# A change to a kernel

A Trainium2 kernel in Tile. Each change is traced through the code before it is run; then its result is given, and at the end why.

## The inputs

From the reference program:

~~~python
D_MODEL = 1024
BATCH = 1
SEQ = 2048
DEPTH = 1
D_MIX = D_MODEL
ATTN_WIDTH = D_MIX // 2
SSM_WIDTH = D_MIX - ATTN_WIDTH
QK_NOPE_DIM = 128
QK_ROPE_DIM = 64
V_HEAD_DIM = 128
N_ATTN_HEADS = ATTN_WIDTH // V_HEAD_DIM
Q_RANK = D_MODEL // 4
KV_RANK = D_MODEL // 8
ROPE_THETA = 10000.0
Q_BLOCK = 128
SSM_GROUP_CH = 16
SSM_GROUPS = SSM_WIDTH // SSM_GROUP_CH
SSM_STATE = 64
DT_MIN = 1e-3
DT_MAX = 1e-1
EPS = 1e-6
SPLITS = (Q_RANK, KV_RANK, QK_ROPE_DIM, ATTN_WIDTH, SSM_WIDTH, SSM_WIDTH)
D_IN = sum(SPLITS)
kernel_name = "hymba_mla_s5_sandwich_encoder"
_drawn_inputs = setup_inputs
def setup_inputs(seed: int = 0) -> dict:
    key = jax.random.key(seed)
    ks = jax.random.split(key, 24)
    f32 = jnp.float32
    L, G, P, H = DEPTH, SSM_GROUPS, SSM_STATE, SSM_GROUP_CH
    def nrm(k, shape, std):
        return jax.random.normal(k, shape, f32) * std
    def gain(k, n):
        return 1.0 + 0.05 * jax.random.normal(k, (L, n), f32)
    x = jax.random.normal(ks[0], (BATCH, SEQ, D_MODEL), f32)
    inc = jax.random.randint(ks[1], (BATCH, SEQ), 1, 3, dtype=jnp.int32)
    positions = jnp.cumsum(inc, axis=1, dtype=jnp.int32) - 1
    n_idx = jnp.arange(P, dtype=f32)
    lam_re = -0.5 + 0.01 * jax.random.normal(ks[2], (L, 2, G, P), f32)
    lam_im = math.pi * n_idx + 0.01 * jax.random.normal(ks[3], (L, 2, G, P), f32)
    log_dt = jax.random.uniform(ks[4], (L, 2, G), f32, math.log(DT_MIN), math.log(DT_MAX))
    return {
        "x": x,
        "positions": positions,
        "pre_norm_g": gain(ks[5], D_MODEL),
        "w_in": nrm(ks[6], (L, D_MODEL, D_IN), D_MODEL ** -0.5),
        "q_norm_g": gain(ks[7], Q_RANK),
        "w_uq": nrm(ks[8], (L, Q_RANK, N_ATTN_HEADS * (QK_NOPE_DIM + QK_ROPE_DIM)), Q_RANK ** -0.5),
        "kv_norm_g": gain(ks[9], KV_RANK),
        "w_ukv": nrm(ks[10], (L, KV_RANK, N_ATTN_HEADS * (QK_NOPE_DIM + V_HEAD_DIM)), KV_RANK ** -0.5),
        "attn_out_g": gain(ks[11], ATTN_WIDTH),
        "s5_lam_re": lam_re,
        "s5_lam_im": lam_im,
        "s5_log_dt": log_dt,
        "s5_b_re": nrm(ks[12], (L, 2, G, P, H), (2.0 * H) ** -0.5),
        "s5_b_im": nrm(ks[13], (L, 2, G, P, H), (2.0 * H) ** -0.5),
        "s5_c_re": nrm(ks[14], (L, 2, G, H, P), (2.0 * P) ** -0.5),
        "s5_c_im": nrm(ks[15], (L, 2, G, H, P), (2.0 * P) ** -0.5),
        "s5_d": nrm(ks[16], (L, SSM_WIDTH), 1.0),
        "w_glu": nrm(ks[17], (L, SSM_WIDTH, SSM_WIDTH), SSM_WIDTH ** -0.5),
        "b_glu": nrm(ks[18], (L, SSM_WIDTH), 0.02),
        "ssm_out_g": gain(ks[19], SSM_WIDTH),
        "w_out": nrm(ks[20], (L, D_MIX, D_MODEL), D_MIX ** -0.5),
        "post_norm_g": gain(ks[21], D_MODEL),
    }
def setup_inputs(seed=0):
    import zlib
    import numpy as np
    out = dict(_drawn_inputs(seed))
    spreads = {}
    factors = {'s5_lam_re': 200.0,
     'b_glu': 8.0,
     'ssm_out_g': 9.221,
     'q_norm_g': 4.24,
     'attn_out_g': 4.163,
     's5_log_dt': 22.216,
     's5_b_re': 29.328,
     's5_b_im': 29.008,
     's5_c_re': 29.104,
     's5_c_im': 29.056,
     's5_lam_im': 8.0}
    for name, (base, spread) in spreads.items():
        noise = np.random.default_rng([zlib.crc32(name.encode()), seed]).standard_normal(out[name].shape)
        drawn = base * np.exp(spread * noise) if base else spread * noise
        out[name] = __import__('jax').numpy.asarray(drawn.astype(out[name].dtype))
    for name, factor in factors.items():
        out[name] = (out[name] * factor).astype(out[name].dtype)
    return out
~~~

## The kernel

This version passes the check below. Parts that the changes do not touch are left out, as marked.

~~~python
import math
from contextlib import ExitStack
import numpy as np
import concourse.bass as bass
import concourse.tile as tile
from concourse import mybir
from concourse.masks import make_identity
from concourse._compat import with_exitstack
F32 = mybir.dt.float32
F32R = mybir.dt.float32r
BF16 = mybir.dt.bfloat16
I32 = mybir.dt.int32
AF = mybir.ActivationFunctionType
ALU = mybir.AluOpType
AX = mybir.AxisListType
PSUM = bass.MemoryType.PSUM
DRAM = bass.MemoryType.DRAM
P = 128
SEQ = 2048
DM = 1024
KD = DM // P
NT = SEQ // P
NH = 4
QR = 256
ROPE = 64
HALF = ROPE // 2
NZ = 448
NG = 32
GH = 16
T = 16
EPS = 1e-6
SCALE = (128 + 64) ** -0.5
MAGIC = 1.5 * 2.0 ** 23
TWO_PI = 2.0 * math.pi
# ... lines 35 to 40 left out
GELU_C = math.sqrt(2.0 / math.pi)
GELU_A = 0.044715
BUDGET = 1560
MANUAL = {mybir.EngineType.PE, mybir.EngineType.Activation, mybir.EngineType.DVE, mybir.EngineType.Pool, mybir.EngineType.SP}
def f32(a):
    return a.bitcast(F32)
class Metered:
    def __init__(self, eng):
        self.eng, self.n = eng, 0
    def __getattr__(self, name):
        f = getattr(self.eng, name)
        def call(out, *a, **k):
            self.n += 60 + math.prod(out.shape[1:])
            return f(out, *a, **k)
        return call
class Scratch:
    def __init__(self, pool, shape, tag):
        self.pool, self.shape, self.tag = pool, list(shape), tag
    def __call__(self):
        n = math.prod(self.shape[1:])
        t = self.pool.tile([P, 32 if n <= 32 else 512], F32, tag=self.tag, name=self.tag)[:, :n]
        return t.rearrange("p (a b) -> p a b", b=self.shape[2]) if len(self.shape) == 3 else t
def reduce_angle(eng, sc, out, ang):
    k = sc()
    eng.tensor_scalar(k, ang, 1.0 / TWO_PI, MAGIC, ALU.mult, ALU.add)
    eng.tensor_scalar(k, k, MAGIC, None, ALU.subtract)
    yield
    eng.scalar_tensor_tensor(out, k, -PI_1, ang, ALU.mult, ALU.add)
    for c in (PI_2, PI_3, PI_4):
        yield
        eng.scalar_tensor_tensor(out, k, -c, out, ALU.mult, ALU.add)
    yield
def sincos(eng, sc, sin_out, cos_out, r):
# ... lines 74 to 80 left out
    yield
    s2 = sc()
    eng.scalar_tensor_tensor(s2, a, 1.0, r, ALU.add, ALU.mult)
    c = [(-1.0) ** n / math.factorial(2 * n) for n in range(1, 8)]
    eng.tensor_scalar(a, z, c[6], None, ALU.mult)
# ... lines 86 to 88 left out
    yield
    eng.scalar_tensor_tensor(sin_out, a, 1.0, s2, ALU.add, ALU.mult)
    yield
    eng.scalar_tensor_tensor(cos_out, s2, -0.5, s2, ALU.mult, ALU.mult)
    eng.tensor_scalar(cos_out, cos_out, 1.0, None, ALU.add)
    yield
def exp_of(eng, sc, pool, out, x):
# ... lines 96 to 107 left out
    e = pool.tile(sc.shape, I32, tag="expi", name="expi")
# ... lines 109 to 112 left out
def bc(ap, dims):
    return ap.to_broadcast(dims)
@with_exitstack
def tile_hymba(ctx, tc, x, pos, inv_freq, pre_g, w_in, q_g, w_uqT, w_uqr, kv_g, w_ukT, w_uv, attn_g,
# ... lines 117 to 120 left out
    V, A, G, PE, SP = nc.vector, nc.scalar, nc.gpsimd, nc.tensor, nc.sync
    xv = x.rearrange("(c s) d -> s c d", s=NT)
    ov = out.rearrange("(c s) d -> s c d", s=NT)
    dram = ctx.enter_context(tc.tile_pool(name="dram", bufs=1, space=DRAM))
    con = ctx.enter_context(tc.tile_pool(name="con", bufs=1))
    sm = ctx.enter_context(tc.tile_pool(name="sm", bufs=4))
    u_d = dram.tile([P, NT, 512], F32, tag="u_d", name="u_d")
    g_d = dram.tile([NT, P, 1024], F32, tag="g_d", name="g_d")
    z_d = dram.tile([NT, P, NZ], F32, tag="z_d", name="z_d")
    o_d = dram.tile([NT, P, 512], F32, tag="o_d", name="o_d")
    y_d = dram.tile([P, NT, 512], F32, tag="y_d", name="y_d")
    k_d = dram.tile([NG, GH, 33, GH], F32, tag="k_d", name="k_d")
    ident = con.tile([P, P], F32, tag="ident", name="ident")
    make_identity(nc, ident)
    nhalf = con.tile([P, 2], F32, tag="nhalf", name="nhalf")
    G.memset(nhalf, -0.5)
    kvg = con.tile([P, 1], F32, tag="kvg", name="kvg")
    kvgs = con.tile([P, 1], F32, tag="kvgs", name="kvgs")
    qg = con.tile([P, 2], F32, tag="qg", name="qg")
    qgs = con.tile([P, 2], F32, tag="qgs", name="qgs")
    preg = con.tile([P, KD], F32, tag="preg", name="preg")
    SP.dma_start(preg, pre_g)
    def small_consts():
        SP.dma_start(kvg, kv_g)
        V.tensor_scalar(kvgs, kvg, SCALE, None, ALU.mult)
        SP.dma_start(qg, q_g)
        V.tensor_scalar(qgs, qg, SCALE, None, ALU.mult)
    def rsqrt_of(ss, n, scale, eps=EPS):
        v = sm.tile([P, n], F32, tag=f"rv{n}", name="rv")
        r = sm.tile([P, n], F32, tag=f"rr{n}", name="rr")
        V.tensor_scalar(v, ss, scale, eps, ALU.mult, ALU.add)
        G.tensor_tensor(r, v, nhalf[:, :n], ALU.pow)
        return r
    def split(hi, lo, src, scale=None):
        if scale is None:
            A.activation(hi, src, AF.Copy)
            V.tensor_tensor(lo, src, f32(hi), ALU.subtract)
        else:
            A.activation(hi, src, AF.Copy, scale=scale)
            V.scalar_tensor_tensor(lo, src, scale, f32(hi), ALU.mult, ALU.subtract)
    def mm3(ps, ahi, alo, bhi, blo, first, last):
        PE.matmul(ps, ahi, bhi, start=first, stop=False)
        PE.matmul(ps, ahi, blo, start=False, stop=False)
        PE.matmul(ps, alo, bhi, start=False, stop=last)
    midp = ctx.enter_context(tc.tile_pool(name="mid", bufs=1, side="right"))
    ropec = midp.tile([P, NT, HALF], F32, tag="ropec", name="ropec")
    ropes = midp.tile([P, NT, 2, HALF], F32, tag="ropes", name="ropes")
# ... lines 168 to 173 left out
    tab_d = dram.tile([P, NG // 4, 4 * n_tab], F32, tag="tab_d", name="tab_d")
    def cmul3(eng2, out_ap, a1, b1, a2, b2, dims, tmp):
        V.tensor_tensor(out_ap, a1, b1, ALU.mult)
        eng2.tensor_tensor(tmp, a2, b2, ALU.mult)
        V.tensor_tensor(out_ap, out_ap, tmp, ALU.add)
    def build(vt, tmp, q_r, q_i, c1, c2, eng2):
        d = [P, 2, T, GH]
        v4 = vt.rearrange("p a (s h) -> p a s h", h=GH)
        t4 = tmp.rearrange("p a (s h) -> p a s h", h=GH)
        def q4(q):
            return bc(q.unsqueeze(1).unsqueeze(3), d)
        def c4(c):
            return bc(c.unsqueeze(2), d)
        cmul3(eng2, v4, q4(q_r), c4(c1), q4(q_i), c4(c2), d, t4)
    ph1, ph1a, ph1b, ph1g = ExitStack(), ExitStack(), ExitStack(), ExitStack()
    def pool(st, name, bufs, **kw):
        return st.enter_context(tc.tile_pool(name=name, bufs=bufs, reuse_waits="tile", **kw))
# ... lines 191 to 203 left out
    BLK = [("z", 0, NZ), ("u", 960, 512), ("ga", 448, 512), ("gs", 1472, 512)]
    wh, wl = {}, {}
    def load_raw(nm, c0, n, k):
        ring, tag = (stg, "st") if k % 4 == 3 else (s5t, "sc")
        raw = ring.tile([P, 512], F32, tag=tag, name=f"raw_{nm}{k}")
        SP.dma_start(raw[:, :n], w_in[k * P:(k + 1) * P, c0:c0 + n])
        return raw
    def split_w(nm, n, k, raw):
        if nm not in wh:
            wh[nm] = wp[nm].tile([P, KD, n], F32R, tag=f"wh_{nm}", name=f"wh_{nm}")
            wl[nm] = wp[nm].tile([P, KD, n], F32R, tag=f"wl_{nm}", name=f"wl_{nm}")
        split(wh[nm][:, k, :], wl[nm][:, k, :], raw[:, :n], preg[:, k:k + 1])
    def load_w(nm, c0, n, ks=range(KD)):
        for k in ks:
            split_w(nm, n, k, load_raw(nm, c0, n, k))
    def load_x(s):
        xt = xp.tile([P, DM], F32, tag="xt", name=f"xt{s}")
        SP.dma_start(xt, xv[s])
        return xt
    def norm_x(xt):
        junk = jp.tile([P, DM], BF16, tag="junk", name="junk")
        ss = sm.tile([P, 1], F32, tag="ss", name="ss")
        A.activation(junk, xt, AF.Square, accum_out=ss)
        r = rsqrt_of(ss, 1, 1.0 / DM)
        V.tensor_scalar(xt, xt, r, None, ALU.mult)
    def turn(xt):
        hh = hp.tile([P, KD, P], F32R, tag="hh", name="hh")
        hl = hp.tile([P, KD, P], F32R, tag="hl", name="hl")
        pts = []
        for j in range(2):
            pt = psT.tile([P, 4, P], F32, tag="pt", name="pt")
            for k in range(4):
                PE.transpose(pt[:, k, :], xt[:, (4 * j + k) * P:(4 * j + k + 1) * P], ident)
            pts.append(pt)
        for j in range(2):
            split(hh[:, 4 * j:4 * j + 4, :], hl[:, 4 * j:4 * j + 4, :], pts[j])
        return hh, hl
    def gemm(nm, n, hh, hl):
        ps = psZ.tile([P, 512], F32, tag="z", name=f"z_{nm}")
        for k in range(KD):
            mm3(ps[:, :n], hh[:, k, :], hl[:, k, :], wh[nm][:, k, :], wl[nm][:, k, :], k == 0, k == KD - 1)
        return ps
    def do_z(s, hh, hl):
        ps = gemm("z", NZ, hh, hl)
        z = stg.tile([P, 512], F32, tag="st", name="zst")
        A.activation(z[:, :NZ], ps[:, :NZ], AF.Copy)
        junk = jp.tile([P, DM], BF16, tag="junk", name="junk")
        ss = sm.tile([P, 2], F32, tag="ss2", name="ss2")
        A.activation(junk[:, :256], z[:, 0:256], AF.Square, accum_out=ss[:, 0:1])
        A.activation(junk[:, 256:384], z[:, 256:384], AF.Square, accum_out=ss[:, 1:2])
        v = sm.tile([P, 2], F32, tag="rv2", name="rv")
        r = sm.tile([P, 2], F32, tag="rr2", name="rr")
# ... lines 256 to 261 left out
    def do_u(s, hh, hl):
        ps = gemm("u", 512, hh, hl)
        st = stg.tile([P, 512], F32, tag="st", name="ust")
        A.activation(st, ps, AF.Copy)
        A.dma_start(u_d[:, s, :], st)
    def do_gate(s, nm, c, hh, hl):
        ps = gemm(nm, 512, hh, hl)
        t = stg.tile([P, 512], F32, tag="tt", name="tt", bufs=2)
        A.activation(t, ps, AF.Tanh, scale=0.5)
        st = stg.tile([P, 512], F32, tag="st", name="gst")
        V.scalar_tensor_tensor(st, t, 1.0, ps, ALU.add, ALU.mult)
        G.dma_start(g_d[s, :, c:c + 512], st)
    VM = Metered(V)
    def rope_tables():
        pi = s5p.tile([P, NT], I32, tag="pi", name="pi")
        pf = s5p.tile([P, NT], F32, tag="pf", name="pf")
        SP.dma_start(pi, pos)
        V.tensor_copy(pf, pi)
        inv = s5p.tile([P, HALF], F32, tag="inv", name="inv")
# ... lines 281 to 288 left out
    def s5_params():
        e = VM
        sc = Scratch(s5t, [P, NG], "scs")
        def new(tag, m=1):
            return s5p.tile([P, NG] + ([m] if m > 1 else []), F32, tag=tag, name=tag)
        def store(nm, ap):
            o, m = F[nm]
            G.dma_start(tab_d[:, :, o:o + 4 * m], ap.rearrange("p (q g) m -> p q (g m)", g=4))
        def neg(src, m):
            t_ = Scratch(s5t, [P, NG, m], "sc")()
            e.tensor_scalar(t_, src, -1.0, None, ALU.mult)
            return t_
# ... lines 301 to 303 left out
        for d in range(2):
            SP.dma_start(ld[64 * d:64 * d + 64, :], bc(log_dt[d:d + 1, :], [64, NG]))
        e.tensor_scalar(lr, lr, -1e-4, None, ALU.min)
        dt, a, b, r1, rT = new("dt"), new("pa"), new("pb"), new("r1"), new("rT")
# ... lines 308 to 347 left out
        while n < T:
            d = [P, NG, n]
            pr, pi_ = bc(wr[:, :, n:n + 1], d), bc(wi[:, :, n:n + 1], d)
            sr, si = wr[:, :, 1:n + 1], wi[:, :, 1:n + 1]
# ... lines 352 to 361 left out
            yield
        sg = Scratch(s5t, [P, NG, GH], "sc")
        for nm, w in (("qr", wr), ("qi", wi)):
            q = sg()
# ... lines 366 to 374 left out
        idx = s5p.tile([P, 16], F32, tag="idx", name="idx")
        G.iota(idx, [[1, 16]], base=0, channel_multiplier=0, allow_small_or_imprecise_dtypes=True)
        ep_r, ep_i = new("epr"), new("epi")
        for nm, src, m in (("b", phi, 16), ("a", ph16, 8)):
            d3 = [P, NG, m]
            sp = Scratch(s5t, d3, "sc")
            hi, lo = new("hi" + nm), new("lo" + nm)
# ... lines 382 to 398 left out
            if nm == "b":
                store("bs", so)
                store("bc", co)
            else:
                store("aa3", so)
                store("aa2", co)
# ... lines 405 to 407 left out
        br, bi = new("br", GH), new("bi", GH)
        d = [P, NG, GH]
        def cm(orr, oi, ar, ai, xr_, xi_):
            ar, ai = bc(ar.unsqueeze(2), d), bc(ai.unsqueeze(2), d)
# ... lines 412 to 442 left out
        pc = psK.tile([P, 512], F32, tag="k", name="pc")
        rawn = neg(rawi, GH)
        yield from wait_steps(1)
        for g in range(NG):
            o = pc[0:GH, g * GH:(g + 1) * GH]
            PE.matmul(o, br[:, g, :], rawr[:, g, :], start=True, stop=False)
            PE.matmul(o, bi[:, g, :], rawn[:, g, :], start=False, stop=True)
        dsk = s5p.tile([GH, NG], F32, tag="dsk", name="dsk")
        SP.dma_start(dsk, s5_d)
        yield from wait_steps(2)
        cst = sg()
        d16 = [GH, NG, GH]
        e.tensor_tensor(cst[0:GH], bc(dsk.unsqueeze(2), d16), bc(ident[0:GH, 0:GH].unsqueeze(1), d16), ALU.mult)
        e.tensor_tensor(cst[0:GH], cst[0:GH], pc[0:GH, :].rearrange("p (g h) -> p g h", g=NG), ALU.add)
        G.dma_start(k_d[:, :, 16, :].rearrange("g i h -> i g h"), cst[0:GH])
        yield
# ... lines 459 to 464 left out
    def tables():
        yield from rope_tables()
        yield from s5_params()
    gen = tables()
    def wait_steps(n):
        for _ in range(n):
            VM.n += BUDGET
            yield
    def step():
        VM.n -= BUDGET
        while VM.n < 0 and next(gen, "end") != "end":
            pass
    def blocks(ss, hs):
        for f in (lambda s, h: do_z(s, *h), lambda s, h: do_u(s, *h),
                  lambda s, h: do_gate(s, "ga", 0, *h), lambda s, h: do_gate(s, "gs", 512, *h)):
            for s, h in zip(ss, hs):
                f(s, h)
                yield
    def absorbed():
        uq = [s5t.tile([P, 512], F32, tag="sc", name=f"uqT{j}") for j in range(2)]
        ukT = s5t.tile([P, 512], F32, tag="sc", name="ukT")
# ... lines 486 to 490 left out
        for k in range(2):
            pw = psZ.tile([P, 512], F32, tag="z", name="pw")
# ... lines 493 to 497 left out
        raw = stg.tile([P, 2, 256], F32, tag="st", name="rawq")
# ... lines 499 to 513 left out
    for s in range(0, NT, 2):
        last = s + 2 == NT
        nxt = []
        blk = blocks((s, s + 1), hs)
        for n in range(4 if last else 8):
            next(blk)
            if s == 0 and n == 0:
                hs.append(turn(xs[1]))
                load_w(*BLK[1])
                small_consts()
            if not last and n == 0:
                xs = [load_x(s + 2), load_x(s + 3)]
            if s == 0 and n in (1, 3):
                load_w(*BLK[2 + n // 2])
            if not last and n in (1, 2):
                norm_x(xs[n - 1])
            if n >= 6:
# ... lines 531 to 538 left out
    kT_h = kp.tile([P, SEQ], F32R, tag="kT_h", name="kT_h")
    kT_l = kp.tile([P, SEQ], F32R, tag="kT_l", name="kT_l")
    kn_h = kp.tile([P, NT, P], F32R, tag="kn_h", name="kn_h")
    kn_l = kp.tile([P, NT, P], F32R, tag="kn_l", name="kn_l")
    krS = kp.tile([P, SEQ], F32R, tag="krS", name="krS")
    wuv = kp.tile([P, 512], F32, tag="wuv", name="wuv")
    def keys(q):
        t4 = slice(4 * q, 4 * q + 4)
        c = slice(q * 512, q * 512 + 512)
        zk = stg.tile([P, 4, P], F32, tag="st", name="zk")
        zr = stg.tile([P, 4, 2, HALF], F32, tag="st", name="zr")
# ... lines 550 to 552 left out
        kr2 = stg.tile([P, 4, 2, ROPE], F32, tag="st", name="kr2")
        kab = stg.tile([P, 2, 4, 2, HALF], F32, tag="tt", name="kab", bufs=2)
# ... lines 555 to 561 left out
        pt = psT.tile([P, 512], F32, tag="pt", name="ptk")
        pr = psZ.tile([P, 512], F32, tag="z", name="ptr")
# ... lines 564 to 572 left out
    def qprep(b, ps_pool, tg):
        qo = [None] * NH
        zq = qt_p.tile([P, 2, QR], F32, tag="zq", name="zq")
        SP.dma_start(zq, z_d[2 * b:2 * b + 2, :, 0:QR].rearrange("s c d -> c s d"))
        yield
        pt = ps_pool.tile([P, 512], F32, tag=tg, name="ptq")
        for k in range(2):
            for t in range(2):
                PE.transpose(pt[:, k * 256 + t * P:k * 256 + (t + 1) * P], zq[:, t, k * P:(k + 1) * P], ident)
        zh = qt_p.tile([P, 2, 256], F32R, tag="zh", name="zh")
        zl = qt_p.tile([P, 2, 256], F32R, tag="zl", name="zl")
        zhf, zlf = (z.rearrange("p a b -> p (a b)") for z in (zh, zl))
        A.activation(zhf, pt, AF.Copy)
        yield
        V.tensor_tensor(zlf, pt, f32(zhf), ALU.subtract)
        yield
        qd = []
        def nope(h):
            qo[h] = qp.tile([P, 4, 256], F32R, tag="qo", name=f"qo{b}_{h}")
            ps = ps_pool.tile([P, 512], F32, tag=tg, name="psq")[:, 0:256]
            w = slice(h * P, (h + 1) * P)
            for k in range(2):
                mm3(ps, wab_h[:, k, w], wab_l[:, k, w], zh[:, k, :], zl[:, k, :], k == 0, k == 1)
            A.activation(qo[h][:, 0, :], ps, AF.Copy, scale=kvgs)
            yield
            V.scalar_tensor_tensor(qo[h][:, 1, :], ps, kvgs, f32(qo[h][:, 0, :]), ALU.mult, ALU.subtract)
            yield
        def rope(t):
            s = 2 * b + t
            ps = ps_pool.tile([P, 512], F32, tag=tg, name="psr")
            w = slice(t * P, (t + 1) * P)
            for k in range(2):
                mm3(ps[:, 0:256], zh[:, k, w], zl[:, k, w], wqr_h[:, k, :], wqr_l[:, k, :], k == 0, k == 1)
            yield
            pv = ps[:, 0:256].rearrange("p (h a b) -> p h a b", h=NH, a=2)
            d = [P, NH, 2, HALF]
            ta = qt_p.tile(d, F32, tag="ta", name="ta")
            tb = qt_p.tile(d, F32, tag="tb", name="tb")
            V.tensor_tensor(ta, pv, bc(ropec[:, s, :].unsqueeze(1).unsqueeze(1), d), ALU.mult)
            V.tensor_tensor(tb, pv[:, :, ::-1, :], bc(ropes[:, s, :, :].unsqueeze(1), d), ALU.mult)
            q2 = qt_p.tile([P, NH, 2, ROPE], F32, tag="qd", name="qd", bufs=2)
            d2 = [P, NH, 2, ROPE]
            G.tensor_tensor(q2, bc(ta.rearrange("p h a b -> p h (a b)").unsqueeze(2), d2),
                            bc(tb.rearrange("p h a b -> p h (a b)").unsqueeze(2), d2), ALU.add)
            qd.append(q2)
            yield
        def rope_turn(t):
            pt = ps_pool.tile([P, NH, P], F32, tag=tg, name="ptr2")
            for h in range(NH):
                PE.transpose(pt[:, h, :], qd[t][:, h].rearrange("p a b -> p (a b)"), ident)
            w = slice(t * P, (t + 1) * P)
            for h in range(NH):
                A.activation(qo[h][:, 2, w], pt[:, h, :], AF.Copy)
            yield
            for h in range(NH):
                V.tensor_tensor(qo[h][:, 3, w], pt[:, h, :], f32(qo[h][:, 2, w]), ALU.subtract)
            yield
        for p_ in (nope(0), nope(1), rope(0), rope(1), nope(2), nope(3), rope_turn(0), rope_turn(1)):
            yield from p_
        return qo
    def both(*gens):
        out, live = [None] * len(gens), list(range(len(gens)))
        while live:
            for i in list(live):
                try:
                    next(gens[i])
                except StopIteration as e:
                    out[i] = e.value
                    live.remove(i)
        return out
    def run(g, n):
        for _ in range(n):
            next(g)
# ... lines 646 to 660 left out
    qp = pool(ph2, "qp", 6)
    ep = pool(ph2, "ep", 13)
    pp = pool(ph2, "pp", 2)
    op = pool(ph2, "op", 2)
    qt_p = pool(ph2q, "qt", 1)
    wab_h = qt_p.tile([P, 2, 512], F32R, tag="wab_h", name="wab_h")
    wab_l = qt_p.tile([P, 2, 512], F32R, tag="wab_l", name="wab_l")
    wqr_h = qt_p.tile([P, 2, 256], F32R, tag="wqr_h", name="wqr_h")
    wqr_l = qt_p.tile([P, 2, 256], F32R, tag="wqr_l", name="wqr_l")
    run(ab, 1)
    q0 = qprep(0, psZ, "z")
    next(q0)
    next(blk)
    run(ks[1], 1)
    run(ks[2], 1)
    run(ks[3], 1)
    V.tensor_scalar(wuv, wuv, kvg, None, ALU.mult)
    run(ab, 1)
    run(q0, 1)
    next(blk)
    run(q0, 1)
    run(ks[2], 1)
    run(ks[3], 1)
    run(q0, 2)
    run(q0, 2)
    run(q0, 2)
    run(ks[3], 1)
    qo0 = []
    def q0run():
        qo0.append((yield from q0))
    both(q0run())
    ph1.close()
    s1 = pool(s5x, "s1", 1, side="right")
    s2 = pool(s5x, "s2", 1, side="right")
    psS = pool(ph2, "psS", 2, space=PSUM)
    psP = pool(ph2, "psP", 2, space=PSUM)
    psA = pool(ph2, "psA", 1, space=PSUM)
    psQ = pool(ph2, "psQ", 1, space=PSUM)
    psM = pool(ph2, "psM", 2, space=PSUM)
    Gt = [s1.tile([P, 258], F32, tag=f"G{i}", name=f"G{i}") for i in range(2)]
    Xm = [s1.tile([P, 2, P], F32, tag=f"X{i}", name=f"X{i}") for i in range(2)]
    Bm = [s1.tile([P, 4, 2, 32], F32, tag=f"Bm{i}", name=f"Bm{i}") for i in range(2)]
    for t_ in Gt + Xm + Bm:
        G.memset(t_, 0.0)
    mask01 = s1.tile([P, 2, P], F32, tag="mask01", name="mask01")
    G.memset(mask01, 1.0)
    G.memset(mask01[0:64, :, P - 1:P], 0.0)
    G.memset(mask01[64:P, :, 0:1], 0.0)
    S5 = {}
    def s5_load(q):
        tb = s1.tile([P, 4 * n_tab], F32, tag="tab", name=f"tab{q}", bufs=2)
        SP.dma_start(tb, tab_d[:, q, :])
        def fld(nm, n=1):
            o, m = F[nm]
            ap = tb[:, o:o + 4 * m * n]
            return ap.rearrange("p (r g m) -> p g r m", r=n, g=4) if n > 1 else ap.rearrange("p (g m) -> p g m", g=4)
        f = dict(qr=fld("qr"), qi=fld("qi"), bt=fld("bt0", 3), bb=fld("br", 2), ct=fld("ct0", 3), aa=fld("aa0", 4),
                 bc=fld("bc"), bs=fld("bs"), rt=fld("rt"), v=[])
        f["u"] = s1.tile([P, NT, 64], F32, tag="u4", name=f"u4_{q}", bufs=2)
        SP.dma_start(f["u"], u_d[:, :, q * 64:(q + 1) * 64])
        S5[q] = f
    def ops4(tile_, q_r, q_i, c1, c2):
        d = [P, 2, T, GH]
        def q4(q):
            return bc(q.unsqueeze(1).unsqueeze(3), d)
        def c4(c):
            return bc(c.unsqueeze(2), d)
        return tile_.rearrange("p a (s h) -> p a s h", h=GH), q4(q_r), c4(c1), q4(q_i), c4(c2)
    def two(tile_, tmp, *o):
        t4, q1, c1, q2, c2 = ops4(tile_, *o)
        V.tensor_tensor(t4, q1, c1, ALU.mult)
        G.tensor_tensor(ops4(tmp, *o)[0], q2, c2, ALU.mult)
    def v_build(q, i):
        f = S5[q]
        vt = s2.tile([P, 2, 256], F32, tag="v", name="v", bufs=5)
        tmp = s2.tile([P, 2, 256], F32, tag="tmp", name="tmp", bufs=2)
        two(vt, tmp, f["qr"][:, i, :], f["qi"][:, i, :], f["ct"][:, i, 0:2, :], f["ct"][:, i, 1:3, :])
        f["v"].append(vt)
        yield
        V.tensor_tensor(vt, vt, tmp, ALU.add)
    def k_build(q):
        f = S5[q]
        bm = Bm[q % 2]
        G.tensor_copy(bm[0:64, :, :, 0:GH], f["bb"][0:64])
        G.tensor_copy(bm[64:P, :, :, GH:32], f["bb"][64:P])
        yield
        pk = psM.tile([P, 512], F32, tag="m", name="pk")
        for i in range(4):
            for ri in range(2):
                PE.matmul(pk[32 * i:32 * i + 32, 0:256], bm[:, i, ri, :], f["v"][i][:, ri, :],
                          start=ri == 0, stop=ri == 1, tile_position=(0, 32 * i))
        ks = s2.tile([P, 256], F32, tag="ks", name="ks")
        A.activation(ks, pk[:, 0:256], AF.Copy)
        yield
        for i in range(4):
            g = 4 * q + i
            SP.dma_start(k_d[g, :, 17:33, :], ks[32 * i:32 * i + GH, :])
            SP.dma_start(k_d[g, :, 0:16, :], ks[32 * i + GH:32 * i + 32, :])
        m3 = s1.tile([P, 4, 384], F32, tag="m3", name="m3", bufs=2)
        kv = k_d[4 * q:4 * q + 4].rearrange("g i l h -> i g (l h)")
        for s8 in range(8):
            SP.dma_start(m3[s8 * GH:(s8 + 1) * GH, :, :], kv[:, :, (8 - s8) * GH:(8 - s8) * GH + 384])
        f["m3"] = m3
    def group(g):
        q, i = divmod(g, 4)
        f = S5[q]
        hs = slice(i * GH, (i + 1) * GH)
        ug = s2.tile([P, T, GH], F32, tag="ug", name="ug")
        G.tensor_copy(ug, f["u"][:, :, hs])
        wt = s2.tile([P, 2, 256], F32, tag="w", name="w")
        tmp = s2.tile([P, 2, 256], F32, tag="tmp", name="tmp", bufs=2)
        two(wt, tmp, f["qr"][:, i, ::-1], f["qi"][:, i, ::-1], f["bt"][:, i, 1:3, :], f["bt"][:, i, 0:2, :])
        yield "pre"
        yield "post"
        V.tensor_tensor(wt, wt, tmp, ALU.add)
        t3 = s2.tile([P, 3, 8, 16], F32, tag="t3", name="t3")
        t3b = s2.tile([P, 3, 8, 16], F32, tag="t3b", name="t3b")
        d = [P, 3, 8, 16]
        def b4(t):
            return bc(t[:, i, :].unsqueeze(1).unsqueeze(1), d)
        G.tensor_tensor(t3, bc(f["aa"][:, i, 1:4, :].unsqueeze(3), d), b4(f["bc"]), ALU.mult)
        G.tensor_tensor(t3b, bc(f["aa"][:, i, 0:3, :].unsqueeze(3), d), b4(f["bs"]), ALU.mult)
        yield "pre"
        pu = psM.tile([P, 512], F32, tag="m", name="pu")
        ugf = ug.rearrange("p s h -> p (s h)")
        for a in range(2):
            PE.transpose(pu[:, a * P:(a + 1) * P], ugf[:, a * P:(a + 1) * P], ident)
        ut = s2.tile([P, 256], F32, tag="ut", name="ut", bufs=2)
        A.activation(ut, pu[:, 0:256], AF.Copy)
        yield "post"
        G.tensor_tensor(t3, t3, t3b, ALU.add)
        t3 = t3.rearrange("p a b c -> p a (b c)")
        yield "pre"
        pw = psM.tile([P, 512], F32, tag="m", name="pw2")
        for ri in range(2):
            for a in range(2):
                j = ri * 2 + a
                PE.transpose(pw[:, j * P:(j + 1) * P], wt[:, ri, a * P:(a + 1) * P], ident)
        wT = s2.tile([P, 512], F32, tag="wT", name="wT")
        A.activation(wT, pw, AF.Copy)
        yield "post"
        yield "pre"
        px = psM.tile([P, 512], F32, tag="m", name="px")
        for ri in range(2):
            for a in range(2):
                j = ri * 2 + a
                PE.matmul(px[:, ri * P:(ri + 1) * P], wT[:, j * P:(j + 1) * P], ut[:, a * P:(a + 1) * P],
                          start=a == 0, stop=a == 1)
        yield "post"
        x3 = px[:, 0:256].rearrange("p (a c) -> p a c", a=2)
        d = [P, 2, P]
        co, si = bc(t3[:, 1:2, :], d), t3[:, ::-2, :]
        ta = s2.tile(d, F32, tag="ta", name="ta")
        tb = s2.tile(d, F32, tag="tb", name="tb")
        V.tensor_tensor(ta, x3, co, ALU.mult)
        V.tensor_tensor(tb, x3[:, ::-1, :], si, ALU.mult)
        d0 = s2.tile(d, F32, tag="d0", name="d0")
        A.activation(d0, mask01, AF.Copy, scale=f["rt"][:, i, :])
        yield "pre"
        yield "post"
        xm, gt = Xm[g % 2], Gt[g % 2]
        V.tensor_tensor(xm[0:64, :, 0:P - 1], ta[0:64, :, 0:P - 1], tb[0:64, :, 0:P - 1], ALU.add)
        V.tensor_tensor(xm[64:P, :, 1:P], ta[64:P, :, 1:P], tb[64:P, :, 1:P], ALU.add)
        yield "pre"
        yield "post"
        xf = xm.rearrange("p a c -> p (a c)")
        df = d0.rearrange("p a c -> p (a c)")
        V.tensor_tensor_scan(gt[0:64, 2:258], df[0:64, :], xf[0:64, :], 0.0, ALU.mult, ALU.add)
        V.tensor_tensor_scan(gt[64:P, 0:256][:, ::-1], df[64:P, ::-1], xf[64:P, ::-1], 0.0, ALU.mult, ALU.add)
        yield "pre"
        yield "post"
        g3 = gt[:, 1:257].rearrange("p (a c) -> p a c", a=2)
        hc = s2.tile(d, F32, tag="hc", name="hc")
        tb2 = s2.tile(d, F32, tag="tb2", name="tb2")
        V.tensor_tensor(hc, g3, co, ALU.mult)
        V.tensor_tensor(tb2, g3[:, ::-1, :], si, ALU.mult)
        V.tensor_tensor(hc, hc, tb2, ALU.subtract)
        yield "pre"
        yield "post"
        yield "pre"
        py = psM.tile([P, 512], F32, tag="m", name="py")
        m, vt = f["m3"][:, i, :], f["v"][i]
        PE.matmul(py[:, 0:256], ut[:, 0:P], m[:, 128:384], start=True, stop=False)
        PE.matmul(py[:, 0:256], ut[:, P:256], m[:, 0:256], start=False, stop=False)
        PE.matmul(py[:, 0:256], hc[:, 0, :], vt[:, 0, :], start=False, stop=False)
        PE.matmul(py[:, 0:256], hc[:, 1, :], vt[:, 1, :], start=False, stop=True)
        if i == 0:
            f["y"] = s1.tile([P, NT, 64], F32, tag="y4", name=f"y4_{q}")
        A.activation(f["y"][:, :, hs], py[:, 0:256].rearrange("p (s h) -> p s h", h=GH), AF.Copy)
        if i == 3:
            SP.dma_start(y_d[:, :, q * 64:(q + 1) * 64], f["y"])
        yield "end"
    PERIOD, S5_0 = 7, 6
    live, extra = [], []
    def s5_pre(t):
        if t == -1:
            s5_load(0)
        if 0 <= t < 4:
            extra.append(v_build(0, t))
        if t == 4:
            extra.append(k_build(0))
        g, o = divmod(t - S5_0, PERIOD)
        if 0 <= g < NG:
            q, i = divmod(g, 4)
            if o == 0:
                live.append(group(g))
                if i == 0 and q < 7:
                    s5_load(q + 1)
            if q < 7 and o == 2:
                extra.append(v_build(q + 1, i))
            if q < 7 and i == 3 and o == 4:
                extra.append(k_build(q + 1))
        for x_ in list(extra):
            if next(x_, "end") == "end":
                extra.remove(x_)
        for x_ in live:
            next(x_)
    def s5_post(t):
        for x_ in list(live):
            if next(x_) == "end":
                live.remove(x_)
    def scores(qo, st, i):
        qt, kb = i % 2, i // 2
        w = slice(qt * P, (qt + 1) * P)
        c = slice(kb * 512, (kb + 1) * 512)
        ps = psS.tile([P, 512], F32, tag="s", name="sc")
        PE.matmul(ps, qo[:, 0, w], kT_h[:, c], start=True, stop=False)
        PE.matmul(ps, qo[:, 0, w], kT_l[:, c], start=False, stop=False)
        PE.matmul(ps, qo[:, 1, w], kT_h[:, c], start=False, stop=False)
        PE.matmul(ps, qo[:, 2, w], krS[:, c], start=False, stop=False)
        PE.matmul(ps, qo[:, 3, w], krS[:, c], start=False, stop=True)
        V.tensor_reduce(st["nm"][:, qt, kb:kb + 1], ps, AX.X, ALU.max, negate=True)
        st["s"] = ps
    def expo(st, i):
        qt, kb = i % 2, i // 2
        e = ep.tile([P, 512], F32, tag="e", name="e")
        A.activation(e, st.pop("s"), AF.Exp, bias=st["nm"][:, qt, kb:kb + 1], accum_out=st["L"][:, qt, kb:kb + 1])
        st["e"][qt, kb] = e
    def stats(st):
        nm, L = st["nm"], st["L"]
        d = [P, 2, 4]
        m = sm.tile([P, 2], F32, tag="m", name="m")
        V.tensor_reduce(m, nm, AX.X, ALU.min)
        f = sm.tile(d, F32, tag="f", name="f")
        V.tensor_tensor(f, bc(m.unsqueeze(2), d), nm, ALU.subtract)
        A.activation(f, f, AF.Exp)
        st["f"] = f
        yield
        V.tensor_tensor(L, L, f, ALU.mult)
        t = sm.tile([P, 2], F32, tag="lt", name="lt")
        V.tensor_reduce(t, L, AX.X, ALU.add)
        V.reciprocal(t, t)
        V.tensor_tensor(f, f, bc(t.unsqueeze(2), d), ALU.mult)
        yield
    def norm(st, i):
        qt, kb = i % 2, i // 2
        e = st["e"][qt, kb]
        A.activation(e, e, AF.Copy, scale=st["f"][:, qt, kb:kb + 1])
    def transp(st, j):
        pt = psP.tile([P, 2, 2, P], F32, tag="p", name="pt2")
        for kk in range(2):
            kt = 2 * j + kk
            for qt in range(2):
                o = (kt % 4) * P
                PE.transpose(pt[:, kk, qt, :], st["e"][qt, kt // 4][:, o:o + P], ident)
        hi = pp.tile([P, 512], F32R, tag="phi", name="phi")
        lo = pp.tile([P, 512], F32R, tag="plo", name="plo")
        ptf = pt.rearrange("p a b c -> p (a b c)")
        A.activation(hi, ptf, AF.Copy)
        st["p"][j] = hi, lo
        return lo, ptf, hi
    def av(st, j):
        if j == 0:
            st["av"] = psA.tile([P, 256], F32, tag="av", name="av")
        hi, lo = st["p"].pop(j)
        for kk in range(2):
            kt = 2 * j + kk
            w = slice(kk * 256, (kk + 1) * 256)
            o = st["av"]
            PE.matmul(o, kn_h[:, kt, :], hi[:, w], start=kt == 0, stop=False)
            PE.matmul(o, kn_l[:, kt, :], hi[:, w], start=False, stop=False)
            PE.matmul(o, kn_h[:, kt, :], lo[:, w], start=False, stop=kt == NT - 1)
        if j == 7:
            st["avs"] = op.tile([P, 256], F32, tag="avs", name="avs")
            A.activation(st["avs"], st["av"], AF.Copy)
    def unit_out(b, h, st):
        a = st["avs"]
        ps = psQ.tile([P, 512], F32, tag="q", name="po")
        for qt in range(2):
            PE.matmul(ps[:, qt * P:(qt + 1) * P], a[:, qt * P:(qt + 1) * P], wuv[:, h * P:(h + 1) * P], start=True, stop=True)
        o = op.tile([P, 2, P], F32, tag="o", name="o")
        A.activation(o, ps[:, 0:256].rearrange("p (a b) -> p a b", a=2), AF.Copy)
        SP.dma_start(o_d[2 * b:2 * b + 2, :, h * P:(h + 1) * P].rearrange("s c d -> c s d"), o)
    wo_h, wo_l, W3 = {}, {}, {}
    NEARLY = 7
    LD = 5
    def wout(pool, raws, k):
        wo_h[k] = pool.tile([P, DM], F32R, tag=f"woh{k}", name=f"woh{k}")
        wo_l[k] = pool.tile([P, DM], F32R, tag=f"wol{k}", name=f"wol{k}")
        raw = raws.tile([P, DM], F32, tag="raw", name="raw")
        SP.dma_start(raw, w_out[k * P:(k + 1) * P, :])
        split(wo_h[k], wo_l[k], raw, W3["ga"][:, k:k + 1])
    def out_weights():
        wp3 = ctx.enter_context(tc.tile_pool(name="wp3", bufs=1, side="right", reuse_waits="tile"))
        rawp = ctx.enter_context(tc.tile_pool(name="rawp", bufs=2, side="right", reuse_waits="tile"))
        ga = wp3.tile([P, KD], F32, tag="ga", name="ga")
        SP.dma_start(ga[:, 0:4], attn_g)
        SP.dma_start(ga[:, 4:8], ssm_g)
        V.tensor_scalar(ga[:, 0:4], ga[:, 0:4], 0.5, None, ALU.mult)
        V.tensor_scalar(ga[:, 4:8], ga[:, 4:8], 0.125, None, ALU.mult)
        halfc = wp3.tile([P, 1], F32, tag="halfc", name="halfc")
        G.memset(halfc, 0.5)
        bglu = wp3.tile([P, 512], F32, tag="bglu", name="bglu")
        SP.dma_start(bglu, bc(b_glu, [P, 512]))
        postg = wp3.tile([P, DM], F32, tag="postg", name="postg")
        SP.dma_start(postg, bc(post_g, [P, DM]))
        wg_h = wp3.tile([P, 4, 512], F32R, tag="wg_h", name="wg_h")
        wg_l = wp3.tile([P, 4, 512], F32R, tag="wg_l", name="wg_l")
        W3.update(ga=ga, bglu=bglu, postg=postg, wg_h=wg_h, wg_l=wg_l, rawp=rawp)
        for k in range(4):
            raw = rawp.tile([P, DM], F32, tag="raw", name="raw")
            SP.dma_start(raw[:, 0:512], w_glu[k * P:(k + 1) * P, :])
            split(wg_h[:, k, :], wg_l[:, k, :], raw[:, 0:512], halfc)
            yield
        for k in range(NEARLY):
            wout(wp3, rawp, k)
            yield
    units = [(b, h) for b in range(8) for h in range(NH)]
    NU = len(units)
    qo = {0: qo0[0]}
    sts = {}
    late, qb, qdone = None, None, None
    NLAG, LAG, AVLAG = 9, 11, 1
    QSTEPS = {0, 1, 2, 5, 6, 7, 8, 9, 10, 13, 14, 17, 18, 21, 22, 23, 24, 25, 26, 27}
    s5_pre(-1)
    for t in range(8 * NU + LAG + AVLAG + 2):
        n, i = divmod(t, 8)
        if n >= 1 and i == 0 and n - 1 < NU:
            run(sts[n - 1]["stats"], 1)
        m, j = divmod(t - NLAG, 8)
        if 0 <= m < NU:
            norm(sts[m], j)
        s5_pre(t)
        if n < NU:
            b, h = units[n]
            if i == 0:
                sts[n] = dict(e={}, p={}, nm=sm.tile([P, 2, 4], F32, tag="nm", name="nm"),
                              L=sm.tile([P, 2, 4], F32, tag="L", name="L"))
            scores(qo[b][h], sts[n], i)
        m, j = divmod(t - LAG, 8)
        lo = transp(sts[m], j) if 0 <= m < NU else None
        if n < NU:
            expo(sts[n], i)
            if i == 7:
                sts[n]["stats"] = stats(sts[n])
                run(sts[n]["stats"], 1)
        if lo is not None:
            V.tensor_tensor(lo[0], lo[1], f32(lo[2]), ALU.subtract)
        m, j = divmod(t - LAG - AVLAG, 8)
        if 0 <= m < NU:
            av(sts[m], j)
        m, j = divmod(t - LAG - AVLAG - 1, 8)
        if 0 <= m < NU and j == 7:
            unit_out(*units[m], sts.pop(m))
        s5_post(t)
        if n < NU and b + 1 < 8:
            k = 8 * h + i
            if k == 0:
                qb = qprep(b + 1, psQ, "q")
            if k in QSTEPS:
                try:
                    next(qb)
                except StopIteration as e_:
                    qo[b + 1] = e_.value
                    qb = None
        if n < NU and h == NH - 1 and i == 7:
            assert b == 7 or b + 1 in qo
            qo.pop(b)
        if late is None and t >= S5_0 + PERIOD * NG + 3 and b == 7:
            s5x.close()
            ph2q.close()
            late = out_weights()
        if late is not None and i % 2 == 1:
            next(late, None)
    for _ in late:
        pass
    ph2.close()
    wp4 = ctx.enter_context(tc.tile_pool(name="wp4", bufs=1, reuse_waits="tile"))
    ld = ctx.enter_context(tc.tile_pool(name="ld", bufs=LD, reuse_waits="tile"))
    tp = ctx.enter_context(tc.tile_pool(name="tp", bufs=2, reuse_waits="tile"))
    ps3 = ctx.enter_context(tc.tile_pool(name="ps3", bufs=4, space=PSUM, reuse_waits="tile"))
    psO = ctx.enter_context(tc.tile_pool(name="psO", bufs=2, space=PSUM, reuse_waits="tile"))
    bglu, postg, wg_h, wg_l = (W3[n] for n in ("bglu", "postg", "wg_h", "wg_l"))
    for k in range(NEARLY, KD):
        wout(wp4, W3["rawp"], k)
    def turned(src, n, tag):
        pts = []
        for j in range(n // 4):
            pt = ps3.tile([P, 4, P], F32, tag="t", name="t")
            for i in range(4):
                PE.transpose(pt[:, i, :], src[:, (4 * j + i) * P:(4 * j + i + 1) * P], ident)
            pts.append(pt)
        hi = tp.tile([P, n, P], F32R, tag=tag + "h", name=tag + "h")
        lo = tp.tile([P, n, P], F32R, tag=tag + "l", name=tag + "l")
        for j, pt in enumerate(pts):
            split(hi[:, 4 * j:4 * j + 4, :], lo[:, 4 * j:4 * j + 4, :], pt)
        return hi, lo
    def load(s):
        m = dict(s=s)
        for nm, n, src in (("y", 512, y_d[:, s, :]), ("o", 512, o_d[s]), ("g", DM, g_d[s]), ("x", DM, xv[s])):
            m[nm] = ld.tile([P, n], F32, tag=nm, name=nm)
            SP.dma_start(m[nm], src)
        return m
    def gelu(m):
        y = m["y"]
        t = tp.tile([P, 512], F32, tag="t", name="t")
        A.activation(t, y, AF.Square)
        V.tensor_scalar(t, t, GELU_A, 1.0, ALU.mult, ALU.add)
        V.tensor_tensor(t, t, y, ALU.mult)
        A.activation(t, t, AF.Tanh, scale=GELU_C)
        yield
        V.scalar_tensor_tensor(y, t, 1.0, y, ALU.add, ALU.mult)
        yield
    def glu(m):
        pg = ps3.tile([P, 512], F32, tag="t", name="pg")
        for k in range(4):
            mm3(pg, m["yh"][:, k, :], m["yl"][:, k, :], wg_h[:, k, :], wg_l[:, k, :], k == 0, k == 3)
        m["pg"] = pg
    def glu2(m):
        y, o, g = m["y"], m["o"], m["g"]
        ss = sm.tile([P, 2], F32, tag="ss2", name="ss2")
        v = tp.tile([P, 512], F32, tag="v", name="v")
        j = tp.tile([P, 512], BF16, tag="jk", name="jk")
        A.activation(j, o, AF.Square, accum_out=ss[:, 0:1])
        V.tensor_tensor(v, m["pg"], bglu, ALU.add)
        A.activation(v, v, AF.Tanh, scale=0.5)
        yield
        V.scalar_tensor_tensor(y, v, 1.0, y, ALU.add, ALU.mult)
        j2 = tp.tile([P, 512], BF16, tag="jk", name="jk2")
        A.activation(j2, y, AF.Square, scale=0.25, accum_out=ss[:, 1:2])
        yield
        r = rsqrt_of(ss, 2, 1.0 / 512)
        V.scalar_tensor_tensor(g[:, 0:512], o, r[:, 0:1], g[:, 0:512], ALU.mult, ALU.mult)
        V.scalar_tensor_tensor(g[:, 512:1024], y, r[:, 1:2], g[:, 512:1024], ALU.mult, ALU.mult)
        yield
    def wout_mm(m, j):
        if j == 0:
            m["po"] = psO.tile([P, DM], F32, tag="o", name="po")
        c = slice(j * 512, (j + 1) * 512)
        for k in range(KD):
            mm3(m["po"][:, c], m["ah"][:, k, :], m["al"][:, k, :], wo_h[k][:, c], wo_l[k][:, c], k == 0, k == KD - 1)
    def post(m):
        sq = tp.tile([P, DM], BF16, tag="sq", name="sq", bufs=1)
        s_ = sm.tile([P, 1], F32, tag="ss", name="ss")
        A.activation(sq, m["po"], AF.Square, accum_out=s_)
        r = rsqrt_of(s_, 1, 1.0 / DM)
        yield
        res = tp.tile([P, DM], F32, tag="res", name="res")
        V.scalar_tensor_tensor(res, m["po"], r, postg, ALU.mult, ALU.mult)
        yield
        V.tensor_tensor(res, res, m["x"], ALU.add)
        SP.dma_start(ov[m["s"]], res)
        yield
    def stage(g):
        if g is not None:
            next(g)
    ms = {0: load(0), 1: load(1)}
    for n in range(NT + 3):
        m0, m1, m2, m3_ = (ms.get(n - k) if 0 <= n - k < NT else None for k in range(4))
        if m1:
            glu(m1)
        p_ = post(m3_) if m3_ else None
        g0 = gelu(m0) if m0 else None
        g1 = glu2(m1) if m1 else None
        stage(p_)
        stage(g0)
# ... lines 1137 to 1153 left out
_OUTS = [((SEQ, DM), "float32")]
def layout(i):
# ... lines 1156 to 1159 left out
    return {
# ... lines 1161 to 1171 left out
        "attn_g": c(i["attn_out_g"][0].reshape(4, P).T),
        "lam_re": c(i["s5_lam_re"][0].transpose(0, 2, 1).reshape(P, NG)),
        "lam_im": c(i["s5_lam_im"][0].transpose(0, 2, 1).reshape(P, NG)),
        "log_dt": c(i["s5_log_dt"][0]),
        "b_re": c(i["s5_b_re"][0].transpose(0, 2, 1, 3).reshape(P, NG, GH)),
        "b_im": c(i["s5_b_im"][0].transpose(0, 2, 1, 3).reshape(P, NG, GH)),
        "c_re": c(i["s5_c_re"][0].transpose(0, 3, 1, 2).reshape(P, NG, GH)),
        "c_im": c(i["s5_c_im"][0].transpose(0, 3, 1, 2).reshape(P, NG, GH)),
        "s5_d": c(i["s5_d"][0].reshape(NG, GH).T),
        "w_glu": c(i["w_glu"][0]),
        "b_glu": c(i["b_glu"][0].reshape(1, 512)),
# ... lines 1183 to 1186 left out
def build(nc, arrays, dbg=None):
    args = [nc.dram_tensor(f"in_{k}_dram", a.shape, mybir.dt.from_np(a.dtype), kind="ExternalInput").ap()
            for k, a in arrays.items()]
    outs = [nc.dram_tensor(f"out_{i}_dram", shape, mybir.dt.from_np(np.dtype(dtype)), kind="ExternalOutput").ap()
            for i, (shape, dtype) in enumerate(_OUTS)]
    with tile.TileContext(nc) as tc:
        tile_hymba(tc, *args, *outs, dbg=dbg)
def kernel(**inputs):
    import concourse.bacc as _bacc
    from concourse.bass_utils import run_bass_kernel_spmd as _run
    arrays = layout({k: np.asarray(v) for k, v in inputs.items()})
    nc = _bacc.Bacc("TRN2", target_bir_lowering=False, num_devices=1)
    build(nc, arrays)
    r = _run(nc, [{f"in_{k}_dram": a for k, a in arrays.items()}], core_ids=[0])
    return r.results[0]["out_0_dram"].reshape(1, SEQ, DM)
~~~

## The check

Each version is built for the chip and then run in the instruction-level simulator with its race detector on. The run must end, and the outputs must be finite and agree with the reference within bounds. A version can fail by a data race, a semaphore race, a deadlock, NaN or inf, wrong values, a read of memory that it has not written, or a refusal by the build. The simulator fills memory that was never written with NaN and refuses most reads of bytes that still belong to an earlier tile. Tile gives a tile its slot at its first write; tiles of one tag take their slots in the order in which the code first writes them, while other ready work may be reordered; a deadlock over slots is found when the kernel is built.

## Change 1, to the kernel above

~~~diff
--- before.py
+++ after.py
@@ -732,12 +732,12 @@
         G.tensor_tensor(ops4(tmp, *o)[0], q2, c2, ALU.mult)
     def v_build(q, i):
         f = S5[q]
-        vt = s2.tile([P, 2, 256], F32, tag="v", name="v", bufs=5)
+        vt = s2.tile([P, 2, 256], F32, tag="v", name="v", bufs=6)
         tmp = s2.tile([P, 2, 256], F32, tag="tmp", name="tmp", bufs=2)
         two(vt, tmp, f["qr"][:, i, :], f["qi"][:, i, :], f["ct"][:, i, 0:2, :], f["ct"][:, i, 1:3, :])
         f["v"].append(vt)
         yield
-        V.tensor_tensor(vt, vt, tmp, ALU.add)
+        G.tensor_tensor(vt, vt, tmp, ALU.add)
     def k_build(q):
         f = S5[q]
         bm = Bm[q % 2]
@@ -772,8 +772,10 @@
         two(wt, tmp, f["qr"][:, i, ::-1], f["qi"][:, i, ::-1], f["bt"][:, i, 1:3, :], f["bt"][:, i, 0:2, :])
         yield "pre"
         yield "post"
-        V.tensor_tensor(wt, wt, tmp, ALU.add)
-        t3 = s2.tile([P, 3, 8, 16], F32, tag="t3", name="t3")
+        G.tensor_tensor(wt, wt, tmp, ALU.add)
+        yield "pre"
+        yield "post"
+        t3 = s2.tile([P, 3, 8, 16], F32, tag="t3", name="t3", bufs=2)
         t3b = s2.tile([P, 3, 8, 16], F32, tag="t3b", name="t3b")
         d = [P, 3, 8, 16]
         def b4(t):
@@ -823,6 +825,8 @@
         V.tensor_tensor(xm[64:P, :, 1:P], ta[64:P, :, 1:P], tb[64:P, :, 1:P], ALU.add)
         yield "pre"
         yield "post"
+        yield "pre"
+        yield "post"
         xf = xm.rearrange("p a c -> p (a c)")
         df = d0.rearrange("p a c -> p (a c)")
         V.tensor_tensor_scan(gt[0:64, 2:258], df[0:64, :], xf[0:64, :], 0.0, ALU.mult, ALU.add)
@@ -834,6 +838,8 @@
         tb2 = s2.tile(d, F32, tag="tb2", name="tb2")
         V.tensor_tensor(hc, g3, co, ALU.mult)
         V.tensor_tensor(tb2, g3[:, ::-1, :], si, ALU.mult)
+        yield "pre"
+        yield "post"
         V.tensor_tensor(hc, hc, tb2, ALU.subtract)
         yield "pre"
         yield "post"
@@ -866,9 +872,9 @@
                 live.append(group(g))
                 if i == 0 and q < 7:
                     s5_load(q + 1)
-            if q < 7 and o == 2:
+            if q < 7 and o == 3:
                 extra.append(v_build(q + 1, i))
-            if q < 7 and i == 3 and o == 4:
+            if q < 7 and i == 3 and o == 5:
                 extra.append(k_build(q + 1))
         for x_ in list(extra):
             if next(x_, "end") == "end":
@@ -991,7 +997,7 @@
     sts = {}
     late, qb, qdone = None, None, None
     NLAG, LAG, AVLAG = 9, 11, 1
-    QSTEPS = {0, 1, 2, 5, 6, 7, 8, 9, 10, 13, 14, 17, 18, 21, 22, 23, 24, 25, 26, 27}
+    QOFF = {0, 1, 2, 4, 5, 6}
     s5_pre(-1)
     for t in range(8 * NU + LAG + AVLAG + 2):
         n, i = divmod(t, 8)
@@ -1026,8 +1032,10 @@
         if n < NU and b + 1 < 8:
             k = 8 * h + i
             if k == 0:
-                qb = qprep(b + 1, psQ, "q")
-            if k in QSTEPS:
+                qb, qn = qprep(b + 1, psQ, "q"), 0
+            held = qn > 0 and qn % 2 == 0
+            if qb and (held if i == 3 else (t - S5_0) % PERIOD in QOFF):
+                qn += 1
                 try:
                     next(qb)
                 except StopIteration as e_:
@@ -1036,7 +1044,7 @@
         if n < NU and h == NH - 1 and i == 7:
             assert b == 7 or b + 1 in qo
             qo.pop(b)
-        if late is None and t >= S5_0 + PERIOD * NG + 3 and b == 7:
+        if late is None and t >= S5_0 + PERIOD * NG + 5 and b == 7:
             s5x.close()
             ph2q.close()
             late = out_weights()
~~~

### Trace

1. Diff in order.
 - `v`: bufs 5 to 6 in `s2` (+2048 B per partition).
 - `v_build`: final add of `vt`, `tmp` goes from V to G.
 - `group`: add of `wt`, `tmp` goes to G, followed by one extra step; `t3` gets bufs=2 (+1536 B).
 - An empty step before the scans on `xm`, `gt`.
 - A step between the `hc`/`tb2` products and the subtract.
 - `v_build` launch from o=2 to 3, `k_build` launch from o=4 to 5.
 - `QSTEPS` replaced by `QOFF`, `qn`, `held`; this moves the `psQ`, `qt_p` and `qp` first writes.
 - `late` threshold from +3 to +5.

2. Operands of the two moved adds. `vt`, `wt`, `tmp` are F32 `s2` tiles in SBUF, shape [P,2,256]. GpSimd cannot touch PSUM, but none of these is there. Each Q7 core reads only its own 16 partitions, and Tile inserts the waits for V's product into `vt`. Legal.

3. Group timeline. Old steps: o0 `ug`/`wt`; o1 add, `t3`, `pu`; o2 `pw`; o3 `px`; o4 `ta`; o5 `xm`; o6 scan; o7 `hc`; o8 `py`. New: o0 `wt`; o1 add; o2 `t3`, `pu`; o3 t3 add, `pw`; o4 `px`; o5 `ta`,`tb`,`d0`; o6 `xm`; o7 empty; o8 scan; o9 products; o10 subtract; o11 `py`, "end". With PERIOD 7, o7 to o11 of group g coincide with o0 to o4 of g+1.

4. Does any single-slot tag get its next first write before an old reader is emitted?
 - `w`: last read o3, next write o7. `ug`: last read o2, next o7. `t3b`: o2 to o3, next o9. `wT`: o3 to o4, next o10.
 - `d0`: o5 to o8, next o12. `ta`,`tb`: o5 to o6, next o12. `hc`: o9 to o11, next o16. `tb2`: o9 to o10, next o16.
 - `t3`: o2 to o9 through `co`/`si`; the next write is at o9, and has its own second slot.
 - `ut`, two slots: o2 to o11, third user at o16.
 - `Xm`/`Gt` alternate by g%2: written o6/o8, read by o9, rewritten 14 steps later.
 - `y4`: first written at o11 of i=0, DMA at o11 of i=3 (21 later), next at 28.
 No tag needs a slot early.

5. Are six `v` slots enough? v(q,i) is last read by `py` at 7i+11 relative to group 4q; v(q+1,i) is first written at 7i+3.
 - i=0: v(q-1,3) is read at relative -7+11=4, so still live at 3; with v(q,0..3) that is 5, plus the new one 6.
 - i=1, at 10: v(q,0) lives to 11, so v(q,0..3), v(q+1,0), new: 6.
 - i=3, at 24: v(q,0) and v(q,1) ended at 11 and 18; v(q,2), v(q,3), v(q+1,0..2), new: 6.
 Exactly six, which explains the raised count.

6. `tmp`, two slots: group at o0, added at o1; `v_build` at o3, added at o4. At the start t=0..4, the add of v(0,t-1) precedes v(0,t) in `extra`. At most one is open after each step.

7. `k_build(q+1)`: launched at i=3, o5 (bm copies), `pk` at o6, DMAs and `m3` at o7. v(q+1,3) is added at o4, so `pk` reads finished sums. `m3` is then written at the first group's o0 and first read at its o11; two slots cover m3(q) until group 4q+3's o11. For q=0 the launch at t=4 is unchanged and `m3` is ready at t=6. `tab` for q+1 loads at o0 of group 4q; the last reader of tab(q-1) is `rt` at o5 of group 4q-1, two steps earlier.

8. `psM`, two slots. `px` is open from o4 post to o5 pre. `py` of g at o11 falls in the same post as `px` of g+1, but `live` puts g first and `py` is evacuated by an activation at once. `pk` at o6 comes after `px` was read. No third open tile.

9. `qprep`: how many nexts? Three, then nope 2×4, rope 2×2, rope_turn 2×2: 19 yields, so 20 nexts. `psQ` (one slot) is open exactly after an even positive `qn`. `unit_out` fires when t-13≡7 mod 8, that is i=4. At i=3, `held` steps only if even, thus closes; if odd nothing opens. So `po` never meets an open tile.

10. Can the faster pace claim a `qp` slot too soon? Six slots: qo(b,0..3), qo(b+1,0..1). qo(b+1,2) at the 12th next needs unit 0 finished (k=7); qo(b+1,3) at the 14th needs unit 1 finished (k=15). The excluded phase is k≡2+3b mod 7.
 - b=0: nexts at 0,1,3,4,5,6,7,8,10,12,13,14,15,17: 12th at 14, 14th at 17.
 - b=1: 12th at 15, 14th at 17. b=2: 14, 17.
 - b=3: 0,1,2,5,6,7,8,9,10,12,13,14,15,16: 14th at 16.
 - b=4: 15, 17 (k=0 is skipped, harmless, since `qb` and `qn` are set). b=5: 14, 16. b=6: 15, 17.
 All past 7 and 15. The remaining six nexts fit before k=31, so the assert holds; `if qb` stops after the StopIteration.

11. End: group 31 starts at t=6+217=223 and ends in `s5_post(234)`. The threshold 6+224+5=235 has b=7 (t 224..255), so `s5x.close()` follows the last `s1`/`s2` access. `late` gets odd steps 235..269, 18 for 11 yields.

12. Space, in bytes per partition, with printed tiles padded to 32 B.
 - `con` 704, `sm` 1408, `mid` 6144, `kp` 43008, `qp` 24576, `ep` 26624, `pp` 8192, `op` 4096, `qt` 24576: 139328.
 - `s1`: G 2112, X 2048, Bm 2048, mask 1024, u4 8192, m3 12288, y4 4096, tab 2×3616 if n_tab is 225 (32+48+32+48+32+32+1, read from the `fld` calls): 39040.
 - `s2`: v 12288, tmp 4096, ks 1024, ug 1024, w 2048, t3 3072, t3b 1536, ut 2048, wT 2048, five of 1024: 34304.
 Sum 212672, against about 208 KiB by the Trainium skill's SBUF page: very little to spare. The table layout and some pool lines are left out, so a small hidden tile could tip this; the printed lines fit.

13. Weighing. Slot order, `psQ` closure, the end threshold and the data dependences all close. The riskiest new access is the first write of v(q+1,i) while old v tiles live, closed by `bufs=6`; the residual doubt is the small margin of space, which would show as a build refusal. The forecast is a pass.

Verdict before the run: it passes the check (chance of passing: 83 in 100).

### Result

The version passed the check.

## Why change 1 passed

A near version deadlocked:

~~~text
DeadlockException: Deadlock detected!
Tile v_3898 (needed by I-3900, InstTensorTensor from kernel.py::731) is waiting for a slot of tag 'v' (without tag= or offset=, a tile's tag is its name) of pool 's2' (bufs=5); all of that tag's slots are held by v_3477, v_3495, v_3509, v_3523, v_3673.
If the tiles on a line above must be live at the same time, raise bufs= for their tag or give some of them another tag.
  line 1205, in kernel: build(nc, arrays)
  line 1198, in build: with tile.TileContext(nc) as tc:
~~~

From that version to this one:

~~~diff
--- before.py
+++ after.py
@@ -733,5 +733,5 @@
     def v_build(q, i):
         f = S5[q]
-        vt = s2.tile([P, 2, 256], F32, tag="v", name="v", bufs=5)
+        vt = s2.tile([P, 2, 256], F32, tag="v", name="v", bufs=6)
         tmp = s2.tile([P, 2, 256], F32, tag="tmp", name="tmp", bufs=2)
         two(vt, tmp, f["qr"][:, i, :], f["qi"][:, i, :], f["ct"][:, i, 0:2, :], f["ct"][:, i, 1:3, :])
@@ -998,5 +998,5 @@
     late, qb, qdone = None, None, None
     NLAG, LAG, AVLAG = 9, 11, 1
-    QOFF = {0, 1, 4, 5, 6}
+    QOFF = {0, 1, 2, 4, 5, 6}
     s5_pre(-1)
     for t in range(8 * NU + LAG + AVLAG + 2):
@@ -1033,6 +1033,8 @@
             k = 8 * h + i
             if k == 0:
-                qb = qprep(b + 1, psQ, "q")
-            if qb and (t - S5_0) % PERIOD in QOFF:
+                qb, qn = qprep(b + 1, psQ, "q"), 0
+            held = qn > 0 and qn % 2 == 0
+            if qb and (held if i == 3 else (t - S5_0) % PERIOD in QOFF):
+                qn += 1
                 try:
                     next(qb)
~~~

The easiest place to break was the `v` ring. A group's last read of `vt` is in the step-11 `py` matmuls, so v(q,0) lives until step 11 of group 4q. With `o == 3`, v(q+1,1) is first written at relative step 7+3 = 10. Live then are v(q,0..3) and v(q+1,0), which is five, and the new tile makes six. `bufs=6` is the line that keeps this right. The old kernel needed five because `py` came at step 8, before the write at 9.

The near version has `bufs=5`, and its message fits this count. `v_3898`, needed by I-3900 (a `InstTensorTensor`), waits while `v_3477`, `v_3495`, `v_3509`, `v_3523` and `v_3673` hold every slot. These are likely v(0,0..3) and v(1,0), with `v_3898` as v(1,1) at t=16; `py` of group 0 is emitted at t=17. Also, `extra` runs before `live`, so the blocked V multiply is emitted before the V subtract into `hc` that `py` reads; this likely closes the cycle, though the message does not name that pair.

The rule, from the message and the code: tiles live together need that many slots. The other two differing hunks are not what the message names.

On a chip. No chip run of this version is shown, and a pass in the simulator leaves that open.

The trace in hindsight. The forecast was right. Step 5 decided it: its count of "Exactly six" live `v` tiles at steps 3, 10 and 24 recounts correctly. The near run's five holders, at what is likely `v_build(1, 1)`, the sixth `v_build`, match it. Step 12's total of 212672 bytes recounts, but it rests on an inferred `n_tab` of 225 and on pool lines left out. The pass settles that the build found space. It also settles that the `psQ` and `qp` pacing in steps 9 and 10 does not deadlock.

To carry over. When a change lengthens a software pipeline or shifts when a producer starts, recount, for each tag with several slots, the tiles still to be read at the moment of the next first write, and compare that with `bufs`.
